# Two-layer gated mixer with adaptive norms, attention, pooling and convolution

A Trainium2 kernel in raw Bass, and a series of changes to it. Each change is traced through the code, then its result is given.

The kernel keeps the activations transposed in `X` and streams 141 weight slabs, all but slab 12 through four half-slab slots of `raw`; ACT and DVE split the slabs into upper and lower parts, except for the first 12, which PE uses unsplit. PE multiplies them into the PSUM banks, ACT and DVE evict the results, and GPSIMD clears accumulators, prepares masks and stores chunks of `X`. The modulation vectors are built in pieces: SP loads units, DVE adds them into the two rows of `acc`, and PE sums each row over partitions into `O`. The attention keys of each layer live in `KT`, a view of the upper half of `X`. Ordering across engines, and within an engine where issue order is not enough, comes from explicit counting semaphores such as `pe_half`, `z_free`, `ada_done` and `h_done`.

## The inputs

The reference program's inputs, by name, type and shape:

~~~text
x: float32 [1, 256, 2048]
c: float32 [1, 2048]
norm_g: float32 [2, 2048]
ada_w: float32 [2, 2048, 6144]
ada_b: float32 [2, 6144]
w_out: float32 [2, 2048, 2048]
ev_w_in: float32 [1, 2048, 6144]
pool_w: float32 [1, 4, 256, 256]
pool_scale: float32 [1, 1024]
moba_qn: float32 [1, 128]
moba_kn: float32 [1, 128]
od_w_in: float32 [1, 2048, 7752]
dsa_qn: float32 [1, 128]
dsa_kn: float32 [1, 128]
conv_w: float32 [1, 31, 1024]
conv_b: float32 [1, 1024]
conv_ln_g: float32 [1, 1024]
conv_ln_b: float32 [1, 1024]
~~~

## The kernel

This version passes the check below. Parts that the changes do not touch are left out, as marked.

~~~python
from contextlib import ExitStack
import concourse.bass as bass
from concourse import mybir
F32 = mybir.dt.float32
F32R = mybir.dt.float32r
ALU = mybir.AluOpType
ACT = mybir.ActivationFunctionType
AX_X = mybir.AxisListType.X
P = 128
D_MODEL = 2048
SEQ = 256
HALF = D_MODEL // 2
KC = D_MODEL // P
HC = HALF // P
QT = SEQ // P
EPS = 1e-6
BIG = 2.56e32
NEG_INF = -1e30
DSA_SEL = SEQ // 4
IDX_HEADS = 8
IDX_DIM = 64
CONV_WIDTH = 31
PAD = CONV_WIDTH - 1
KEYS = P + SEQ
U0, Q0, V0, G0, O0 = 0, 8, 24, 32, 48
AB1, QI1, KW1, Q1, V1, G1, O1 = 64, 80, 84, 85, 101, 109, 125
N_SLABS = 141
AHEAD = 2
K0, K1 = Q0 + 8, Q1 + 8
PIECE = 1024
UNITS = D_MODEL // P
GROUP = 4
FIRST = 4 * UNITS
PIECES = [("h", 0, 0), ("h", 0, 1), ("h", 0, 2), ("h", 0, 3), ("h", 1, 0), ("h", 1, 1), ("gate", 0, 0),
          ("gate", 0, 1), ("h", 1, 2), ("h", 1, 3), ("gate", 1, 0), ("gate", 1, 1)]
UNIT_RATES = ((10, 34, 2), (34, 45, 1), (45, 47, 2), (47, 48, 1), (48, 62, 2),
              (62, 70, 1), (70, 72, 2), (110, 111, 2), (112, 113, 2), (115, 117, 1), (121, 125, 1), (125, 132, 2))
H_PIECE = {0: (0, 1, 2, 3), 1: (4, 5, 8, 9)}
GATE = {0: 6, 1: 10}
WIDE = (12, 8)
UNSPLIT = WIDE[0]
C_C = 0
C_NORM = C_C + KC
C_ADAB = C_NORM + 2 * KC
C_PSC = C_ADAB + len(PIECES) * HC
C_QK = C_PSC + HC
C_CW = C_QK + 4
C_CB = C_CW + HC * CONV_WIDTH
C_LG = C_CB + HC
C_LB = C_LG + HC
N_PAR = C_LB + HC
def shift_col(layer, j):
    return HC * H_PIECE[layer][j // GROUP] + 4 * (j % GROUP // 2) + 2 + j % 2
# ... lines 54 to 71 left out
def build(nc, xT, params, pool_w, w_slabs, ada_units, x1_dram, outT):
    ctx = ExitStack()
    with ctx:
        def sb(name, shape, dt=F32):
            return ctx.enter_context(nc.sbuf_tensor(name, shape, dt))
        def sem(name):
            return ctx.enter_context(nc.semaphore(name))
# ... lines 79 to 87 left out
        X = sb("X", [P, KC, SEQ])
        V = sb("V", [P, QT, HALF])
        Y = sb("Y", [P, HC, SEQ])
        U = sb("U", [P, HC, PAD + SEQ])
        T = sb("T", [P, 2, SEQ])
        SG = sb("SG", [P, 2, SEQ])
        SP = sb("SP", [P, 2, KEYS])
        PTs = sb("PTs", [P, 2, KEYS])
        KD = sb("KD", [P, QT, P])
        D = sb("D", [P, KEYS])
        MK = sb("MK", [P, KEYS])
        DS = sb("DS", [P, 2, KEYS])
        ident = sb("ident", [P, P])
        ones = sb("ones", [P, P])
        QI = sb("QI", [P, IDX_HEADS // 2, SEQ])
        KW = sb("KW", [P, SEQ])
        KI = sb("KI", [P, SEQ])
# ... lines 105 to 114 left out
        rl = sb("rl", [P, 2, QT])
        m8 = sb("m8", [P, QT, 8])
        wi = sb("wi", [P, QT, IDX_HEADS])
        lnh = sb("lnh", [P, 2 * HC])
        qgain = sb("qgain", [P, 2])
        ksum = sb("ksum", [P, QT, HC])
        rc = sb("rc", [P, 16])
        psum = [ctx.enter_context(nc.psum_tensor(f"bank{i}", [P, 512], F32)) for i in range(8)]
        Z, S, PT, O, M, XB = psum[0:2], psum[2:4], psum[4], psum[5], psum[6], psum[7]
        VX = V[:].rearrange("p a (b t) -> p (a b) t", t=SEQ)
        KT = X[:, HC:2 * HC, :].rearrange("p a t -> p (a t)").rearrange("p (q n) -> p q n", q=QT)
        PW = V[:].rearrange("p a (b c) -> p (a b) c", c=512).rearrange("p g (k n) -> p g k n", k=2)
        poolA, poolB = (t[:].rearrange("p a b -> p (a b)")[:, 0:2 * (SEQ + 16)].rearrange("p (c t) -> p c t", c=2)
                        for t in (SP, PTs))
        par_in, x_in, pw_in = sem("par_in"), sem("x_in"), sem("pw_in")
        raw_in = [sem(f"raw_in{i}") for i in range(4)]
        y_in = [sem(f"y_in{i}") for i in range(2)]
        ada_in = [sem(f"ada_in{i}") for i in range(8)]
        hi_done = sem("hi_done")
# ... lines 134 to 180 left out
        N_TAPS = HC * CONV_WIDTH
        block = ctx.enter_context(nc.Block())
        def run(eng, w0, w1, step):
            with eng.Fori(0, (w1 - w0) // 2) as t:
                step(w0, t)
                step(w0 + 1, t)
            if (w1 - w0) % 2:
                step(w1 - 1, None)
        def now(w, t):
            return w if t is None else w + 2 * t
        def unit_slot(n):
            return n % 8 if n < FIRST else n % 4
        def unit_uses(n, t):
            uses = n // 8 + 1 if n < FIRST else FIRST // 8 + (n - FIRST) // 4 + 1
            return uses if t is None else uses + t
        def unit_at(n):
            slot = unit_slot(n)
            if slot < 4:
                return ada[:, slot, :]
            if slot < 6:
                return V[:, slot - 4, :]
            return Y[:, 4 * (slot - 6):4 * (slot - 5), :].rearrange("p a t -> p (a t)")
        def half_slot(w, half):
            return (2 * w + half) % 4
        def half_uses(w, half, t):
            n = (2 * w + half) // 4 + 1
            return n if t is None else n + t
        def x_written(eng, layer, count):
            last = (O0, O1)[layer] + count - 1
            for w in (last - 1, last):
                eng.wait_ge(z_free[w % 2], w // 2 + 2)
        def wide(s):
            return (Z[0], Z[1], S[0], S[1], PT, XB)[s // 2][:, s % 2 * SEQ:(s % 2 + 1) * SEQ]
        def flat(ap):
            return ap.rearrange("p a t -> p (a t)")
        def bank_uses(w, t):
            return w // 2 if t is None else w // 2 + t
        def spare_half(half):
            return Y[:, 4 * half:4 * half + 4, :].rearrange("p a (b n) -> p (a b) n", n=P)
        def load_spare(eng):
            eng.wait_ge(ada_done, FIRST + 4)
            for half in range(2):
                eng.dma_start(spare_half(half), w_slabs[UNSPLIT:UNSPLIT + 1, :, 8 * half:8 * half + 8, :]
                              .rearrange("a p k n -> p (a k) n")).then_inc(y_in[half], 16)
        def load_slab(eng, w, t):
            for half in range(2):
                slot = half_slot(w, half)
                if w == UNSPLIT + 2:
                    eng.wait_ge(pe_half, 2 * (w - 2) + half + 1)
                    eng.sem_inc(raw_in[slot], 16)
                elif w > UNSPLIT:
                    eng.wait_ge(lo_done, 2 * now(w, t) + half + 1)
                    if w == UNSPLIT + 1:
                        eng.wait_ge(pe_half, 2 * w + half + 1)
                elif w >= 2:
                    eng.wait_ge(pe_half, 2 * w + half + 1)
                k0 = K0 if w < V0 else K1
                if k0 <= w < k0 + HC:
                    second = (w - k0) % 2
                    k = 8 * second + 4 * half
                    eng.dma_start(raw[:, slot].rearrange("p (a k) n -> p a (k n)", a=2),
                                  w_slabs[bass.ds(now(w - second, t), 2), :, k:k + 4, :]
                                  .rearrange("a p k n -> p a (k n)")).then_inc(raw_in[slot], 16)
                    continue
                eng.dma_start(raw[:, slot], w_slabs[bass.ds(now(w, t), 1), :, 8 * half:8 * half + 8, :]
                              .rearrange("a p k n -> p (a k) n")).then_inc(raw_in[slot], 16)
        @block.sync
        def _(sp):
            sp.sem_inc(lo_done, 4 + 2 * UNSPLIT)
            sp.sem_inc(ada_done, 4)
            sp.dma_start(par[:], params).then_inc(par_in, 16)
            def load_units(n, count, t):
                for u in range(count):
                    unit = n + u if t is None else n + u + 4 * t
                    if n >= FIRST:
                        sp.wait_ge(ada_done, unit + 1)
                    elif unit >= 8:
                        sp.wait_ge(ada_done, unit - 3)
                    sp.dma_start(unit_at(n + u), ada_units[bass.ds(unit, 1)].rearrange("a p n -> p (a n)"))\
                      .then_inc(ada_in[unit_slot(n + u)], 16)
            load_units(0, 6, None)
            sp.dma_start(X[:], xT).then_inc(x_in, 16)
            load_units(6, FIRST - 6, None)
            load_slab(sp, UNSPLIT - 2, None)
            load_slab(sp, UNSPLIT - 1, None)
            load_spare(sp)
            load_units(*units_at(10), None)
            load_slab(sp, UNSPLIT + 2, None)
            load_slab(sp, UNSPLIT + 1, None)
            load_units(*units_at(11), None)
            load_units(*units_at(12), None)
            def step(w, t):
                load_slab(sp, w + AHEAD, t)
                load_units(*units_at(w), t)
# ... lines 275 to 282 left out
            for j in range(KC - 4, KC):
                w = O1 + j
                sp.wait_ge(z_free[w % 2], w // 2 + 2)
                sp.dma_start(outT[:, j:j + 1, :], X[:, j:j + 1, :]).then_inc(last_store, 16)
            sp.wait_ge(last_store, 4 * 16)
        @block.gpsimd
        def _(pool):
            n = [0]
            def own(ins):
                n[0] += 1
                ins.then_inc(pool_self, 1)
                pool.wait_ge(pool_self, n[0])
            pool.memset(acc[:, 0, :], 0.0).then_inc(acc_zero, 1)
            pool.memset(acc[:, 1, :], 0.0).then_inc(acc_zero, 1)
            pool.memset(tab[:], 1.0).then_inc(const, 1)
            pool.memset(ones[:], 1.0).then_inc(const, 1)
            own(pool.memset(ident[:], 0.0))
            pool.affine_select(out=ident[:], in_=ident[:], compare_op=ALU.not_equal, fill=1.0, base=0,
                               pattern=[[-1, P]], channel_multiplier=1).then_inc(const, 1)
            pool.memset(U[:, :, 0:PAD], 0.0).then_inc(const, 1)
            pool.iota(rc[:], pattern=[[1, 16]], base=1, channel_multiplier=0,
                      allow_small_or_imprecise_dtypes=True).then_inc(const, 1)
            for c0, c1, q0 in ((0, P, 0), (P, KEYS, P)):
                own(pool.iota(D[:, c0:c1], pattern=[[1, c1 - c0]], base=-q0, channel_multiplier=-1,
# ... lines 307 to 309 left out
            def clear(piece):
                pool.wait_ge(mod_sum, piece - 1)
                pool.memset(acc[:, piece % 2, :], 0.0).then_inc(acc_zero, 1)
            def slopes(layer, heads=range(HC)):
                mask = D if layer == 0 else MK
                for h in heads:
                    a = HC * layer + h
                    if a >= 2:
                        pool.wait_ge(s_added, a - 1)
                    pool.tensor_scalar(DS[:, a % 2, :], mask[:], 2.0 ** -(h + 1), None, ALU.mult)\
                        .then_inc(ds_ready, 1)
            def load_x(layer, m):
                src = xT if layer == 0 else x1_dram
                if m >= 2:
                    pool.wait_ge(pv_done, HC * (layer + 1))
                    out = VX[:, 4 * (m - 2):4 * (m - 1), :]
                elif layer == 0:
                    pool.wait_ge(d_ready, 4)
                    out = U[:, 4 * m:4 * (m + 1), PAD:PAD + SEQ]
                else:
                    pool.wait_ge(ln_out, HC)
                    out = U[:, 4 * m:4 * (m + 1), PAD:PAD + SEQ]
                pool.dma_start(out, src[:, 4 * m:4 * m + 4, :]).then_inc(xr_in[m], 16)
            def store_x(layer, m):
                x_written(pool, layer, 4 * (m + 1))
                pool.dma_start((x1_dram if layer == 0 else outT)[:, 4 * m:4 * m + 4, :],
                               X[:, 4 * m:4 * m + 4, :]).then_inc(store[m], 16)
            clear(2)
            clear(3)
            clear(4)
            clear(5)
            pool.dma_start(PW, pool_w).then_inc(pw_in, 16)
            clear(6)
            load_x(0, 0)
# ... lines 344 to 346 left out
            slopes(0, range(2, HC))
            load_x(0, 2)
            load_x(0, 3)
            own(pool.memset(PTs[:, 0, :], 0.0))
            for c0, c1, q0 in ((0, P, 0), (P, KEYS, P)):
                pool.affine_select(out=PTs[:, 0, c0:c1], in_=PTs[:, 0, c0:c1], compare_op=ALU.is_ge,
                                   fill=NEG_INF, base=q0, pattern=[[-1, c1 - c0]],
                                   channel_multiplier=1).then_inc(cm_ready, 1)
            clear(8)
            clear(9)
            store_x(0, 0)
            store_x(0, 1)
            clear(10)
            store_x(0, 2)
            store_x(0, 3)
            clear(11)
            pool.wait_ge(z_free[KW1 % 2], KW1 // 2 + 2)
            pool.dma_start(KI[IDX_DIM:2 * IDX_DIM, :], KW[0:IDX_DIM, :]).then_inc(ki_in, 16)
            pool.wait_ge(mask_ready, 1)
            slopes(1)
            for m in range(4):
                pool.wait_ge(store[m], 16)
            load_x(1, 2)
            load_x(1, 3)
# ... lines 371 to 374 left out
            for m in range(3):
                pool.wait_ge(store[m], 32)
        @block.scalar
        def _(act):
            act.sem_inc(pe_half, 4)
            act.sem_inc(hi_done, 2 * UNSPLIT)
            n = [0]
            def own(ins):
                n[0] += 1
                ins.then_inc(act_seq, 1)
                act.wait_ge(act_seq, n[0])
            def hi(w, t, halves=(0, 1)):
                for half in halves:
                    slot = half_slot(w, half)
                    if w == UNSPLIT:
                        act.wait_ge(y_in[half], 16)
                        act.activation(whi[:, slot], spare_half(half), ACT.Copy).then_inc(hi_done, 1)
                        continue
                    act.wait_ge(raw_in[slot], 16 * half_uses(w, half, t))
                    if w >= UNSPLIT + 2:
                        act.wait_ge(pe_half, 2 * now(w, t) + half + 1)
                    act.activation(whi[:, slot], raw[:, slot], ACT.Copy).then_inc(hi_done, 1)
            def product(w, t):
                act.wait_ge(pe_half, 2 * now(w, t) + 2 + 4)
            def root(i, cols):
                act.wait_ge(var_ready, i + 1)
                act.activation(st[:, 1, 0:cols], st[:, 0, 0:cols], ACT.Sqrt).then_inc(root_done, 1)
            def square_x(i, j):
                if i >= 2:
                    act.wait_ge(stat_done, i - 1)
                act.activation(T[:, i % 2, :], X[:, j, :], ACT.Square).then_inc(sq_done, 1)
            def full_h(chunks):
                for j in chunks:
                    col = shift_col(0, j)
                    act.wait_ge(xr_done, j + 1)
                    act.activation(X[:, j, :], X[:, j, :], ACT.Identity, bias=mod[:, col:col + 1])\
                       .then_inc(h_done, 1)
                    act.wait_ge(h_done, j + 1)
                    act.activation(hhi[:, j, :], X[:, j, :], ACT.Copy).then_inc(hhi_done, 1)
            def upper_h(layer, chunks):
                for j in chunks:
                    col = shift_col(layer, j)
                    act.wait_ge(xr_done, KC * layer + j + 1)
                    act.activation(hhi[:, j, :], X[:, j, :], ACT.Identity, bias=mod[:, col:col + 1])\
                        .then_inc(hhi_done, 1)
            def step_qk(w, t, q0, kind, layer):
                hi(w + AHEAD, t)
                evict_qk(w, t, q0, kind, layer)
            def evict_qk(w, t, q0, kind, layer):
                product(w, t)
                gain = qgain[:, layer:layer + 1] if kind == "q" else 1.0
                act.activation(X[:, bass.ds(now(w, t) - q0, 1), :].rearrange("p a t -> p (a t)"),
                               Z[w % 2][:, 0:SEQ], ACT.Copy, scale=gain)
                act.activation(T[:, w % 2, :], Z[w % 2][:, 0:SEQ], ACT.Square).then_inc(z_free[w % 2], 1)
            def evict_k(w, k0):
                pair = (w - k0) // 2
                if (w - k0) % 2:
                    product(w, None)
                    bank = Z[(k0 + pair) % 2]
                    act.activation(KT[:, :, 2 * P * pair:2 * P * (pair + 1)],
                                   bank[:].rearrange("p (a b) -> p a b", a=QT), ACT.Copy)
                    if pair:
                        b = (k0 + pair - 1) % 2
                        act.wait_ge(z_free[b], (k0 + 1 - b) // 2 + 1 + 2 * ((pair - 1) // 2 + 1))
                    for n in range(4):
                        q, h = n // 2, 2 * pair + n % 2
                        ins = act.activation(SG[:, q, n % 2 * P:(n % 2 + 1) * P], bank[:, n * P:(n + 1) * P],
                                             ACT.Square, accum_out=ksum[:, q, h:h + 1])
                    ins.then_inc(z_free[(k0 + pair) % 2], 2)
            def evict_v(w, v0, layer):
                pair = (w - v0) // 2
                if (w - v0) % 2:
                    product(w, None)
# ... lines 448 to 450 left out
            def tanh_gate(w, t, g0, layer):
                product(w, t)
                i = KC * layer + now(w, t) - g0
                if t is not None or i >= 2:
                    act.wait_ge(gated, i - 1)
                act.activation(T[:, w % 2, :], Z[w % 2][:, 0:SEQ], ACT.Tanh, scale=0.5).then_inc(tanh_done, 1)
            def round_gated(w, t, g0, layer):
                c = now(w, t) - g0
                act.wait_ge(gated, KC * layer + c + 1)
                act.activation(ghi[:, bass.ds(c, 1), :].rearrange("p a t -> p (a t)"), SG[:, w % 2, :],
                               ACT.Copy).then_inc(ghi_done, 1)
            def step_g(w, t, g0, layer):
                hi(w + AHEAD, t)
                tanh_gate(w, t, g0, layer)
                round_gated(w - 1, t, g0, layer)
            def attend(layer, i):
# ... lines 467 to 477 left out
                if 0 <= i - 1 < HC:
                    a = HC * layer + i - 1
                    act.wait_ge(pt_done, a + 1)
                    if a >= 2:
                        act.wait_ge(pv_done, a - 1)
                    act.activation(PTs[:, a % 2, :], PT[:, 0:KEYS], ACT.Copy).then_inc(pt_copied, 1)
                if 0 <= i - 2 < HC:
                    a = HC * layer + i - 2
# ... lines 486 to 494 left out
            def pool_evict(g):
                act.wait_ge(pool_mm, g + 1)
                for o in range(2):
                    j = 2 * g + o
                    act.activation(Y[:, j, :], PT[:, o * SEQ:(o + 1) * SEQ], ACT.Copy,
                                   scale=par[:, C_PSC + j:C_PSC + j + 1]).then_inc(pool_out, 1)
            def warm(func):
                act.activation(tab[:], tab[:], func)
# ... lines 503 to 511 left out
            act.wait_ge(x_in, 16)
            for j in range(KC):
                square_x(j, j)
            root(0, QT)
            act.wait_ge(ada_in[unit_slot(12)], 16 * unit_uses(12, None))
            load_slab(act, 0, None)
            load_slab(act, 1, None)
            act.wait_ge(spread, 1)
            act.activation(DS[:, 0, 0:SEQ], XB[:, 0:SEQ], ACT.Copy).then_inc(r_copied, 1)
            for g in range(3):
                full_h(range(GROUP * g, GROUP * (g + 1)))
                load_slab(act, 3 * g + 2, None)
                load_slab(act, 3 * g + 3, None)
                if g < 2:
                    load_slab(act, 3 * g + 4, None)
            full_h(range(12, 14))
            full_h(range(14, 16))
            hi(12, None)
            act.wait_ge(pe_half, 2 * WIDE[0] + 4)
            act.wait_ge(hlo_done, KC)
            for s in range(8):
                read = act.activation(U[:, s, PAD:PAD + SEQ], wide(s), ACT.Copy)
                if s < 4:
                    read.then_inc(z_free[s // 2], 3)
# ... lines 536 to 568 left out
            def square_new(j, t):
                w = O0 + j
                act.wait_ge(z_free[w % 2], bank_uses(w, t) + 2)
                act.wait_ge(stat_done, KC + now(j, t) - 1)
                act.activation(T[:, j % 2, :], flat(X[:, bass.ds(now(j, t), 1), :]), ACT.Square)\
                   .then_inc(sq_done, 1)
            def step_o0(w, t):
                hi(w + AHEAD, t, (0,))
                square_new(w - O0 - 1, t)
                hi(w + AHEAD, t, (1,))
# ... lines 579 to 626 left out
            def step_qi(w, t):
                hi(w + AHEAD, t)
                product(w, t)
                act.activation(QI[:, bass.ds(now(w, t) - QI1, 1), :].rearrange("p a t -> p (a t)"),
                               Z[w % 2][:, 0:SEQ], ACT.Copy).then_inc(z_free[w % 2], 1)
# ... lines 632 to 685 left out
        def _(pe):
# ... lines 687 to 689 left out
            def keep_warm(count, bank=PT):
                for _ in range(count):
                    mm(bank[:, 0:P], ones[:], ident[:], start=True, stop=True)
            def slab(w, t, ahi, alo, gated_last=None, between=None):
                out = Z[w % 2][:, 0:SEQ]
                pe.wait_ge(z_free[w % 2], bank_uses(w, t) + 1)
                for half in range(2):
                    s = half_slot(w, half)
                    pe.wait_ge(lo_done, 2 * now(w, t) + half + 1 + 4)
                    for k in range(8):
                        c = 8 * half + k
                        if gated_last is not None and c >= KC - 2:
                            pe.wait_ge(glo_done, gated_last - KC + c + 1)
                        mm(out, whi[:, s, k, :], ahi[:, c, :], start=(c == 0), stop=False)
                        mm(out, whi[:, s, k, :], alo[:, c, :], start=False, stop=False)
                        last = mm(out, wlo[:, s, k, :], ahi[:, c, :], start=False, stop=(c == KC - 1))
                        if between is not None and c < KC - 1:
                            between(c)
                    last.then_inc(pe_half, 1)
# ... lines 709 to 729 left out
            def wide_chunk(layer, w0, c):
# ... lines 731 to 741 left out
                for s in range(count):
# ... lines 743 to 745 left out
                    if k == 7:
                        last.then_inc(pe_half, 1)
            def unsplit_chunk(c):
                pe.wait_ge(h_done, c + 1)
                for s in range(WIDE[0]):
                    half, k = (WIDE[0] * c + s) // 8, (WIDE[0] * c + s) % 8
                    slot = half_slot(0, half)
                    if s == 0 or k == 0:
                        pe.wait_ge(raw_in[slot], 16 * half_uses(0, half, None))
                    last = mm(wide(s), raw[:, slot, k, :], X[:, c, :], start=(c == 0 and s % 2 == 0), stop=(c == KC - 1),
                              skip_group_check=True)
                    if k == 7:
                        last.then_inc(pe_half, 1)
            def slab_h(w, t):
                slab(w, t, hhi, hlo)
            def slab_g(w, t):
                slab(w, t, ghi, glo)
            def by_token(bank, chunk, first, last):
                for q in range(QT):
                    ins = mm(bank[:, q:q + 1], chunk[:, q * P:(q + 1) * P], ones[:, 0:1],
                             start=(first and q == 0), stop=last, skip_group_check=True)
                return ins
            def x_stat(i, runtime=None):
                pe.wait_ge(sq_done, (i if runtime is None else runtime) + 1)
                by_token(M, T[:, i % 2, :], i % KC == 0, i % KC == KC - 1).then_inc(stat_done, 1)
            def spread_token(i):
                pe.wait_ge(diag_ready, i + 1)
                for q in range(QT):
                    ins = mm(XB[:, q * P:(q + 1) * P], ones[:], KD[:, q, :], start=True, stop=True)
                ins.then_inc(spread, 1)
            def reduce_part(p, j, half=False):
                if j == 0 and not half:
                    pe.wait_ge(ada_done, UNITS * (p + 1) + 4)
                    if p >= 1:
                        pe.wait_ge(mod_done, p)
                    if p >= 6:
                        pe.wait_ge(o_copied, HC if p < 10 else 2 * HC)
                ins = mm(O[:, j:j + 1], acc[:, p % 2, j * P:(j + 1) * P], ones[:, 0:1], start=True, stop=True)
                if j == HC - 1:
                    ins.then_inc(mod_sum, 1)
                return ins
            def reduce_piece(p):
                for j in range(HC):
                    reduce_part(p, j)
            def with_piece(p):
                return lambda c: c < HC and reduce_part(p, c)
# ... lines 792 to 808 left out
            def slab_v(w, v0, keys=False):
                pair, second = (w - v0) // 2, (w - v0) % 2
                b = (v0 + pair) % 2
                bank = Z[b]
                if not second:
                    pe.wait_ge(z_free[b], (v0 + 1 - b) // 2 + 1 + 2 * (pair // 2))
                for half in range(2):
                    s = half_slot(w, half)
                    pe.wait_ge(lo_done, 2 * w + half + 1 + 4)
                    for k in range(4):
                        c = 8 * second + 4 * half + k
                        upper, lower = flat(whi[:, s, 2 * k:2 * k + 2, :]), flat(wlo[:, s, 2 * k:2 * k + 2, :])
                        if keys:
                            upper, lower = (x[:, s].rearrange("p (a k) n -> p a k n", a=2)[:, :, k, :]
                                            for x in (whi, wlo))
                        for q in range(QT):
                            out, tokens = bank[:, q * SEQ:(q + 1) * SEQ], slice(q * P, (q + 1) * P)
                            if keys:
                                out = out.rearrange("p (a n) -> p a n", a=2)
                            mm(out, hhi[:, c, tokens], upper, start=(c == 0 and q == 0), stop=False,
                               skip_group_check=True)
                            mm(out, hlo[:, c, tokens], upper, start=False, stop=False, skip_group_check=True)
                            last = mm(out, hhi[:, c, tokens], lower, start=False, stop=(c == KC - 1),
                                      skip_group_check=True)
                    last.then_inc(pe_half, 1)
            def attend(layer, v0, w):
                i = w - v0 - 3
                if 0 <= i + 1 < HC:
                    a = HC * layer + i + 1
                    pe.wait_ge(kdiag, a + 1)
                    if a:
                        pe.wait_ge(kmul, a)
                    for q in range(QT):
                        ins = nc.tensor.transpose(M[:, q * P:(q + 1) * P], KD[:, q, :], ident[:])
                    ins.then_inc(kb_done, 1)
                if 0 <= i < HC:
                    a = HC * layer + i
                    pe.wait_ge(kmul, a + 1)
                    if i == 0:
                        pe.wait_ge(s_read, 4 * (layer + 1))
                    if a >= 2:
                        pe.wait_ge(s_added, a - 1)
                    keys = KT[:, :, i * P:(i + 1) * P]
                    mm(S[a % 2][:, 0:P], X[:, i, 0:P], keys[:, 0, :], start=True, stop=True)
                    mm(S[a % 2][:, P:KEYS].rearrange("p (a n) -> p a n", a=2), X[:, i, P:SEQ], keys,
                       start=True, stop=True)\
                        .then_inc(scored, 1)
                if 0 <= i - 1 < HC:
                    a = HC * layer + i - 1
                    pe.wait_ge(p_scaled, 2 * (a + 1))
                    if a:
                        pe.wait_ge(pt_copied, a)
                    else:
                        pe.wait_ge(pool_out, HC)
                    for keys in range(0, KEYS, P):
                        ins = nc.tensor.transpose(PT[:, keys:keys + P], SP[:, a % 2, keys:keys + P], ident[:])
                    ins.then_inc(pt_done, 1)
                if 0 <= i - 2 < HC:
                    a, h = HC * layer + i - 2, i - 2
                    pe.wait_ge(pt_copied, a + 1)
                    b = (v0 + h // 2) % 2
                    pe.wait_ge(z_free[b], (v0 + 1 - b) // 2 + 1 + 2 * (h // 4 + 1))
                    pe.wait_ge(mod_done, 6 if layer == 0 else 10)
                    if a:
                        pe.wait_ge(o_copied, a)
                    mm(O[:, 0:SEQ], V[:, 0, h * P:(h + 1) * P], PTs[:, a % 2, 0:SEQ], start=True, stop=False)
                    mm(O[:, P:SEQ], V[:, 1, h * P:(h + 1) * P], PTs[:, a % 2, SEQ:KEYS],
                       start=False, stop=True).then_inc(pv_done, 1)
            def logits(hh):
                c, p0 = hh // 2, IDX_DIM * (hh % 2)
                keys = KW if p0 == 0 else KI
                if hh == 0:
                    pe.wait_ge(z_free[KW1 % 2], KW1 // 2 + 2)
                    pe.wait_ge(s_read, 8)
                if hh == 1:
                    pe.wait_ge(ki_in, 16)
                if hh >= 2:
                    pe.wait_ge(relu, hh - 1)
                mm(S[hh % 2][:, 0:P], QI[p0:p0 + IDX_DIM, c, 0:P], keys[p0:p0 + IDX_DIM, 0:P],
                   start=True, stop=True)
                mm(S[hh % 2][:, P:KEYS], QI[p0:p0 + IDX_DIM, c, P:SEQ], keys[p0:p0 + IDX_DIM, :],
                   start=True, stop=True).then_inc(logit, 1)
            pe.wait_ge(const, 3)
            for i in range(KC):
                x_stat(i)
            for p in range(3):
                if p:
                    pe.wait_ge(ada_done, UNITS * p + 14 + 4)
                reduce_piece(p)
                if p == 0:
                    spread_token(0)
                keep_warm(6, M)
                for c in range(GROUP * p, GROUP * (p + 1)):
                    if c == 11:
                        pe.wait_ge(ada_done, UNITS * 3 + 8 + 4)
                        pe.wait_ge(mod_done, 3)
                        for j in range(4):
                            ins = reduce_part(3, j, half=True)
                        ins.then_inc(half_sum, 1)
                    unsplit_chunk(c)
            unsplit_chunk(12)
            unsplit_chunk(13)
            pe.wait_ge(ada_done, UNITS * 4 + 4)
            for j in range(4, HC):
                reduce_part(3, j)
            keep_warm(6, M)
            unsplit_chunk(14)
            unsplit_chunk(15)
            def slab_stat(q0):
                def step(w, t):
                    slab_h(w, t)
                    qk_stats(w - 1, t, q0)
                return step
# ... lines 922 to 949 left out
                    pool_product(3)
                attend(0, V0, w)
            run(pe, 37, 42, slab_h)
            slab(42, None, hhi, hlo, between=with_piece(6))
            run(pe, 43, O0, slab_h)
            pe.wait_ge(glo_done, KC - 2)
            slab(48, None, ghi, glo, KC)
            slab_g(49, None)
            slab(50, None, ghi, glo, between=with_piece(7))
            x_stat(KC)
            slab_g(51, None)
            x_stat(KC + 1)
            def slab_x(w, t):
                slab_g(w, t)
                x_stat(KC + w - O0 - 2, runtime=KC + now(w, t) - O0 - 2)
            run(pe, 52, 56, slab_x)
            slab_x(56, None)
            slab_x(57, None)
            run(pe, 58, AB1, slab_x)
            x_stat(2 * KC - 2)
            for j in range(4):
                reduce_part(8, j)
            x_stat(2 * KC - 1)
            for j in range(4, HC):
                reduce_part(8, j)
            keep_warm(4)
            spread_token(1)
            keep_warm(6)
# ... lines 978 to 1023 left out
        def _(dve):
            n = [0]
            def seq(ins):
                n[0] += 1
                ins.then_inc(dve_seq, 1)
            def settle():
                dve.wait_ge(dve_seq, n[0])
            def lo(w, t, halves=(0, 1)):
                for half in halves:
                    s = half_slot(w, half)
                    dve.wait_ge(hi_done, 2 * now(w, t) + half + 1)
                    source = spare_half(half) if w == UNSPLIT else raw[:, s]
                    dve.tensor_tensor(wlo[:, s], source, whi[:, s].bitcast(F32), ALU.subtract)\
                        .then_inc(lo_done, 1)
            def add_units(first, count, t):
                for u in range(count):
                    unit = first + u if t is None else first + u + 4 * t
                    p = first // UNITS
                    k = unit - UNITS * p
                    dve.wait_ge(ada_in[unit_slot(first + u)], 16 * unit_uses(first + u, t))
                    dve.wait_ge(ada_done, unit + 4)
                    dve.scalar_tensor_tensor(acc[:, p % 2, :], unit_at(first + u), cact[:, bass.ds(k, 1)],
                                             acc[:, p % 2, :], ALU.mult, ALU.add).then_inc(ada_done, 1)
            def units(w, t):
                first, count = units_at(w)
                if count:
                    if t is None and first % UNITS == 0:
                        dve.wait_ge(acc_zero, first // UNITS + 1)
                    add_units(first, count, t)
            def half_units(first, count):
                for unit in range(first, first + count):
                    u, p, half = unit % UNITS, unit // UNITS, PIECE // 2
                    out = acc[:, p % 2, PIECE // 2 * (u // 8):PIECE // 2 * (u // 8 + 1)]
                    k = 2 * (u % 8)
                    dve.wait_ge(ada_in[unit_slot(unit)], 16 * unit_uses(unit, None))
                    dve.wait_ge(ada_done, unit + 4)
                    seq(dve.scalar_tensor_tensor(out, unit_at(unit)[:, 0:half], cact[:, k:k + 1], out,
                                                 ALU.mult, ALU.add))
                    settle()
                    dve.scalar_tensor_tensor(out, unit_at(unit)[:, half:], cact[:, k + 1:k + 2], out,
                                             ALU.mult, ALU.add).then_inc(ada_done, 1)
            def keep_cols(p, c0, c1):
                return dve.tensor_tensor(mod[:, p * HC + c0:p * HC + c1], O[:, c0:c1],
                                         par[:, C_ADAB + p * HC + c0:C_ADAB + p * HC + c1], ALU.add)
            def keep_piece(p, first=0):
                dve.wait_ge(mod_sum, p + 1)
                keep_cols(p, first, HC).then_inc(mod_done, 1)
            def gain_cols(layer, g, h0, h1):
                p, j = H_PIECE[layer][g], GROUP * g + 2 * h0
# ... lines 1073 to 1077 left out
            def make_gain(layer, g, h0=0):
                dve.wait_ge(mod_done, H_PIECE[layer][g] + 1)
                gain_cols(layer, g, h0, 2).then_inc(gain_ready, 1)
            def rsqrt(i, cols, src, count, keys=None):
                a, s, r, y = (st[:, k, 0:cols] for k in (0, 1, 2, 3))
                if keys is not None:
# ... lines 1084 to 1086 left out
                    settle()
                dve.tensor_scalar(a, src, 1.0 / count, EPS, ALU.mult, ALU.add).then_inc(var_ready, 1)
                a = st[:, 0, 0:cols]
                dve.wait_ge(root_done, i + 1)
# ... lines 1091 to 1094 left out
                seq(dve.scalar_tensor_tensor(st[:, 4, 0:cols], y, -0.5, a, ALU.mult, ALU.mult))
                settle()
                seq(dve.scalar_tensor_tensor(rr[:, 0:cols], st[:, 4, 0:cols], 1.5, r, ALU.add, ALU.mult))
                settle()
            def token_diag():
                for q in range(QT):
                    ins = dve.tensor_scalar(KD[:, q, :], ident[:], rr[:, q:q + 1], None, ALU.mult)
                ins.then_inc(diag_ready, 1)
            def norm_x(layer, j):
                if layer or j not in (12, 13):
                    dve.wait_ge(gain_ready, 4 * layer + j // GROUP + 1)
                if layer and j % 4 == 0:
                    dve.wait_ge(store[j // 4], 16)
                factors = (DS[:, 0, 0:SEQ], XB[:, 0:SEQ])[layer]
                dve.scalar_tensor_tensor(X[:, j, :], X[:, j, :], hgain[:, j:j + 1], factors,
                                         ALU.mult, ALU.mult).then_inc(xr_done, 1)
            def lower_h(layer, j):
                col = shift_col(layer, j)
                dve.wait_ge(xr_done, KC * layer + j + 1)
# ... lines 1114 to 1118 left out
                dve.scalar_tensor_tensor(hlo[:, j, :], X[:, j, :], mod[:, col:col + 1],
                                         hhi[:, j, :].bitcast(F32), ALU.add, ALU.subtract).then_inc(hlo_done, 1)
            def make_h(layer, chunks, lead=2):
                for i in range(len(chunks) + lead):
# ... lines 1123 to 1126 left out
            def gate(w, t, g0, layer):
# ... lines 1128 to 1132 left out
                dve.scalar_tensor_tensor(SG[:, w % 2, :], T[:, w % 2, :], 1.0, Z[w % 2][:, 0:SEQ],
                                         ALU.add, ALU.mult).then_inc(z_free[w % 2], 1)
                if src is X and t is None:
                    dve.wait_ge(o_copied, i + 1 - HC * (1 + layer) if layer == 0 else HC + (w - g0) + 1)
# ... lines 1137 to 1145 left out
            def add_x(w, t, o0, layer):
                j = now(w, t) - o0
                second, seg = (w - o0) // HC, (w - o0) % HC
                dve.wait_ge(pe_half, 2 * now(w, t) + 2 + 4)
                gcol = GATE[layer] * HC
                seg = seg if t is None else seg + 2 * t
                x = VX[:, bass.ds(seg, 1), :] if second else U[:, bass.ds(seg, 1), PAD:PAD + SEQ]
                out, factor = flat(X[:, bass.ds(j, 1), :]), mod[:, bass.ds(gcol + j, 1)]
                if layer == 1:
                    seq(dve.scalar_tensor_tensor(out, Z[w % 2][:, 0:SEQ], factor, flat(x), ALU.mult, ALU.add))
                    settle()
                    dve.scalar_tensor_tensor(out, Z[w % 2][:, SEQ:2 * SEQ], factor, out,
                                             ALU.mult, ALU.add).then_inc(z_free[w % 2], 1)
                    return
                dve.scalar_tensor_tensor(out, Z[w % 2][:, 0:SEQ], factor, flat(x),
                                         ALU.mult, ALU.add).then_inc(z_free[w % 2], 1)
            def pool_branch(g):
                win = 2 ** (g + 1)
# ... lines 1164 to 1218 left out
            def a0(layer, i):
                return HC * layer + i
# ... lines 1221 to 1296 left out
            def plain(w, t):
                lo(w + AHEAD, t, (0,))
                units(w, t)
                lo(w + AHEAD, t, (1,))
# ... lines 1301 to 1340 left out
            def step_g(g0, layer):
                def step(w, t):
                    plain(w, t)
                    split_gated(w - 1, t, g0, layer)
                    gate(w, t, g0, layer)
                return step
# ... lines 1347 to 1409 left out
            def conv_silu(w):
                for j in range(2 * (w - 116), 2 * (w - 115)):
                    dve.wait_ge(ln_act, j + 1)
                    dve.scalar_tensor_tensor(Y[:, j, :], U[:, j, 0:SEQ], 1.0, Y[:, j, :],
                                             ALU.add, ALU.mult).then_inc(ln_out, 1)
# ... lines 1415 to 1426 left out
            def second_layer_step(w):
                if w < V1:
                    plain(w, None)
                else:
                    attention_step(w, V1, G1, 1)
# ... lines 1432 to 1512 left out
def kernel(**inputs):
# ... lines 1514 to 1516 left out
    def slabs(w):
        k, n = w.shape
        return w.reshape(k // P, P, n // P, P).transpose(2, 1, 0, 3)
    def cols(v):
        return v.reshape(-1, P).T
# ... lines 1522 to 1533 left out
    def by_token(v):
        return v.reshape(HC // 2, 2, P, KC, P).transpose(0, 2, 3, 1, 4).reshape(HC // 2, P, 2, KC, P)\
            .transpose(0, 2, 1, 3, 4).reshape(HC, P, KC, P)
    def wide(first):
        return first.transpose(2, 0, 1, 3).reshape(len(first), KC, P, P).transpose(0, 2, 1, 3)
# ... lines 1539 to 1548 left out
    def two_rows(units):
        return units.reshape(UNITS // 2, 2, P, 2, PIECE // 2).transpose(3, 0, 2, 1, 4).reshape(UNITS, P, PIECE)
# ... lines 1551 to 1568 left out
    args = [nc.dram_tensor(name, a.shape, F32, kind="ExternalInput").ap() for name, a in arrays.items()]
    args.append(nc.dram_tensor("x1_dram", (P, KC, SEQ), F32, kind="Internal").ap())
    args.append(nc.dram_tensor("outT", (P, KC, SEQ), F32, kind="ExternalOutput").ap())
# ... lines 1572 to 1576 left out
~~~

## The check

Each version is built for the chip and then run in the instruction-level simulator with its race detector on. The run must end, and the outputs must be finite and agree with the reference within bounds. A version can fail by a data race (a PSUM bank conflict among them), a semaphore race, a deadlock, NaN or inf, wrong values, a read of memory that it has not written, or a refusal by the build. The simulator fills memory that was never written with NaN and refuses most reads of bytes that still belong to an earlier tile.

## Change 1, to the kernel above

~~~diff
--- before.py
+++ after.py
@@ -518,12 +518,10 @@
             load_slab(act, 1, None)
             act.wait_ge(spread, 1)
             act.activation(DS[:, 0, 0:SEQ], XB[:, 0:SEQ], ACT.Copy).then_inc(r_copied, 1)
-            for g in range(3):
-                full_h(range(GROUP * g, GROUP * (g + 1)))
-                load_slab(act, 3 * g + 2, None)
-                load_slab(act, 3 * g + 3, None)
-                if g < 2:
-                    load_slab(act, 3 * g + 4, None)
+            for c0, c1, slabs in ((0, 2, (2,)), (2, 4, (3, 4)), (4, 8, (5, 6)), (8, 10, (7,)), (10, 12, (8, 9))):
+                full_h(range(c0, c1))
+                for w in slabs:
+                    load_slab(act, w, None)
             full_h(range(12, 14))
             full_h(range(14, 16))
             hi(12, None)
~~~

On ACT, the `full_h` calls for chunks 0 to 11 are split into five groups instead of three, with the `load_slab` calls for slabs 2 to 9 spread between them in unchanged order. Two things are to be checked: whether every `pe_half` count awaited in `load_slab` can be reached from the `h_done` increments already issued, and whether each `raw` half is refilled only after `unsplit_chunk` has read it.

`act.sem_inc(pe_half, 4)` starts the count at 4, and `load_slab` awaits `2 * w + half + 1`, so the second half of slab w needs 2w - 2 releases by PE. `unsplit_chunk` reads 12 tiles per chunk and releases a half at every eighth tile. Slabs 2 to 9 therefore need 2, 3, 4, 6, 7, 8, 10 and 11 chunks. At their calls `h_done` has been raised 2, 4, 4, 8, 8, 10, 12 and 12 times.

Those chunks read only earlier slabs: chunk 10 ends at tile 131, which is half 16, slab 8. The reductions before chunks 4 and 8 feed the `gain_ready` counts that `norm_x` awaits for those chunks, so PE has passed them. Piece 3's half precedes chunk 11, which no slab here needs.

Half n goes to slot n % 4 and waits for n - 3 releases, which ends with half n - 4, the slot's previous content. The release sits on a matmul, and the Trainium skill's TensorE page says matmuls complete in program order, so the reads are over before each refill.

Verdict: it passes the check.

Result: the version passed the check.

## Change 2, to the kernel above

~~~diff
--- before.py
+++ after.py
@@ -433,9 +433,6 @@
                     bank = Z[(k0 + pair) % 2]
                     act.activation(KT[:, :, 2 * P * pair:2 * P * (pair + 1)],
                                    bank[:].rearrange("p (a b) -> p a b", a=QT), ACT.Copy)
-                    if pair:
-                        b = (k0 + pair - 1) % 2
-                        act.wait_ge(z_free[b], (k0 + 1 - b) // 2 + 1 + 2 * ((pair - 1) // 2 + 1))
                     for n in range(4):
                         q, h = n // 2, 2 * pair + n % 2
                         ins = act.activation(SG[:, q, n % 2 * P:(n % 2 + 1) * P], bank[:, n * P:(n + 1) * P],
~~~

In `evict_k`, the wait on the previous pair's `z_free` count, which stood before the four `ACT.Square` activations into `SG`, is removed. Two things are to be checked: whether one pair's writes to `SG` are ordered after the previous pair's writes without that wait, and whether the remaining `z_free` waits cover every access to the `Z` banks and `ksum`.

On each odd key slab `evict_k` issues four squares that cover all of `SG`, so pair 1 rewrites the bytes of pair 0. The wait left before them is `product(w, None)`, on PE's `pe_half`. In layer 0 `k0` is 16: pair 0 uses `Z[0]` and pair 1 uses `Z[1]`. PE's `slab_v` opens pair 1 after `z_free[1]` reaches 9, while pair 0's last square raises `z_free[0]`. PE first needs that count, 11 on `z_free[0]`, when it opens pair 2. Pair 1's product can thus be complete while pair 0's squares are unfinished.

ACT's queue gives issue order only; the Trainium skill's VectorE page reports a ScalarE accumulator output read stale by the next op without a semaphore.

The banks stay covered, since 11 on `z_free[0]` is reached only through the increment of 2 on pair 0's fourth square. `ksum` uses column `h = 2 * pair + n % 2`, so pairs write different columns. `SG[:, 0, 0:P]`, however, is written by pair 0 and then by pair 1 with no wait between them that covers pair 0's squares, which is a data race.

Verdict: it fails with a data race.

Result: the version failed with a data race.

~~~text
RaceCondition: Single-core race (core 0)
WRITE(SG) without proper synchronization with prior op WRITE(SG) which is Activation instruction #121, but this WRITE is only synchronized with Activation instructions through #119.
Prior Instruction I-1379 : ACT Activation out=[dt.float32@SG_set:[[512, 128], [1, 128]], dt.float32@ksum_set:[[16, 128], [1, 1]]] in=[dt.float32@bank0_set:[[512, 128], [1, 128]], 0, 1, 0] func=ActivationFunctionType.Square 
Current Instruction I-1400 : ACT Activation out=[dt.float32@SG_set:[[512, 128], [1, 128]], dt.float32@ksum_set+2:[[16, 128], [1, 1]]] in=[dt.float32@bank1_set:[[512, 128], [1, 128]], 0, 1, 0] func=ActivationFunctionType.Square 
~~~

## Change 3, to the kernel above

~~~diff
--- before.py
+++ after.py
@@ -884,10 +884,8 @@
                     pe.wait_ge(ki_in, 16)
                 if hh >= 2:
                     pe.wait_ge(relu, hh - 1)
-                mm(S[hh % 2][:, 0:P], QI[p0:p0 + IDX_DIM, c, 0:P], keys[p0:p0 + IDX_DIM, 0:P],
-                   start=True, stop=True)
-                mm(S[hh % 2][:, P:KEYS], QI[p0:p0 + IDX_DIM, c, P:SEQ], keys[p0:p0 + IDX_DIM, :],
-                   start=True, stop=True).then_inc(logit, 1)
+                mm(S[hh % 2][:, 0:P], QI[:, c, 0:P], keys[:, 0:P], start=True, stop=True)
+                mm(S[hh % 2][:, P:KEYS], QI[:, c, P:SEQ], keys[:], start=True, stop=True).then_inc(logit, 1)
             pe.wait_ge(const, 3)
             for i in range(KC):
                 x_stat(i)
~~~

In `logits`, both matmuls now contract over all 128 partitions of `QI` and of `KW` or `KI`, instead of the 64 belonging to one head. Two things are to be checked: whether the added rows of `KW` and `KI` contribute zero to each head's product, and whether all 128 rows of both buffers are written, and those writes awaited, before the matmuls read them.

`QI[:, c, :]` holds two heads: the lines before the change take rows 0 to 63 for even `hh` and rows 64 to 127 for odd `hh`, through `c, p0 = hh // 2, IDX_DIM * (hh % 2)`. With 128 rows, head 0's product also adds head 1's query rows times rows 64 to 127 of `KW`. Where those key rows are written, what they hold decides values only, and values are compared after the run has ended.

`KI` is filled by `pool.dma_start(KI[IDX_DIM:2 * IDX_DIM, :], KW[0:IDX_DIM, :]).then_inc(ki_in, 16)`. Its destination is rows 64 to 127, over all 256 columns. `logits(1)` has `p0` = 64, so `keys` is `KI`, and PE awaits 16 on `ki_in`, which is this one transfer. The unchanged operand `keys[p0:p0 + IDX_DIM, 0:P]` named exactly the rows that it writes.

The new operand `keys[:, 0:P]` names partitions 0 to 127. The awaited transfer supplies 64 of them, and rows 0 to 63 still hold the simulator's fill. The first matmul for `hh` = 1 therefore reads memory that was never written, before any output can be compared.

Verdict: it reads memory that it has not written, or goes out of bounds.

Result: the version read memory that it had not written, or went out of bounds.

~~~text
RuntimeError: Attempt to read data for sbuf tensor KI (id: 30) accessed memory that's partially uninitialized
~~~

## Change 4, on top of change 1

~~~diff
--- before.py
+++ after.py
@@ -121,6 +121,7 @@
         rc = sb("rc", [P, 16])
         psum = [ctx.enter_context(nc.psum_tensor(f"bank{i}", [P, 512], F32)) for i in range(8)]
         Z, S, PT, O, M, XB = psum[0:2], psum[2:4], psum[4], psum[5], psum[6], psum[7]
+        squares = SP[:, 0, 0:SEQ]
         VX = V[:].rearrange("p a (b t) -> p (a b) t", t=SEQ)
         KT = X[:, HC:2 * HC, :].rearrange("p a t -> p (a t)").rearrange("p (q n) -> p q n", q=QT)
         PW = V[:].rearrange("p a (b c) -> p (a b) c", c=512).rearrange("p g (k n) -> p g k n", k=2)
@@ -260,7 +261,17 @@
                       .then_inc(ada_in[unit_slot(n + u)], 16)
             load_units(0, 6, None)
             sp.dma_start(X[:], xT).then_inc(x_in, 16)
-            load_units(6, FIRST - 6, None)
+            def load_halves(p):
+                for n in range(UNITS):
+                    unit, half, u = UNITS * p + n, n // 8, n % 8
+                    sp.wait_ge(ada_done, unit - 3)
+                    sp.dma_start(unit_at(unit).rearrange("p (a n) -> p a n", a=2),
+                                 ada_units[UNITS * p + 2 * u:UNITS * p + 2 * u + 2, :,
+                                           PIECE // 2 * half:PIECE // 2 * (half + 1)]
+                                 .rearrange("a p n -> p a n")).then_inc(ada_in[unit_slot(unit)], 16)
+            load_units(6, 2 * UNITS - 6, None)
+            load_halves(2)
+            load_units(3 * UNITS, UNITS, None)
             load_slab(sp, UNSPLIT - 2, None)
             load_slab(sp, UNSPLIT - 1, None)
             load_spare(sp)
@@ -330,6 +341,13 @@
                     pool.wait_ge(ln_out, HC)
                     out = U[:, 4 * m:4 * (m + 1), PAD:PAD + SEQ]
                 pool.dma_start(out, src[:, 4 * m:4 * m + 4, :]).then_inc(xr_in[m], 16)
+            def add_square(j):
+                pool.wait_ge(sq_done, KC + j + 1)
+                if j == 0:
+                    own(pool.tensor_copy(squares, T[:, 0, :]))
+                else:
+                    own(pool.tensor_tensor(squares, squares, T[:, j % 2, :], ALU.add))
+                pool.sem_inc(stat_done, 1)
             def store_x(layer, m):
                 x_written(pool, layer, 4 * (m + 1))
                 pool.dma_start((x1_dram if layer == 0 else outT)[:, 4 * m:4 * m + 4, :],
@@ -353,11 +371,15 @@
                                    fill=NEG_INF, base=q0, pattern=[[-1, c1 - c0]],
                                    channel_multiplier=1).then_inc(cm_ready, 1)
             clear(8)
+            pool.wait_ge(pt_done, HC)
+            add_square(0)
+            add_square(1)
             clear(9)
-            store_x(0, 0)
-            store_x(0, 1)
+            for m in range(3):
+                for j in range(4 * m + 2, 4 * m + 6):
+                    add_square(j)
+                store_x(0, m)
             clear(10)
-            store_x(0, 2)
             store_x(0, 3)
             clear(11)
             pool.wait_ge(z_free[KW1 % 2], KW1 // 2 + 2)
@@ -889,21 +911,27 @@
             pe.wait_ge(const, 3)
             for i in range(KC):
                 x_stat(i)
-            for p in range(3):
-                if p:
-                    pe.wait_ge(ada_done, UNITS * p + 14 + 4)
-                reduce_piece(p)
-                if p == 0:
-                    spread_token(0)
-                keep_warm(6, M)
-                for c in range(GROUP * p, GROUP * (p + 1)):
-                    if c == 11:
-                        pe.wait_ge(ada_done, UNITS * 3 + 8 + 4)
-                        pe.wait_ge(mod_done, 3)
-                        for j in range(4):
-                            ins = reduce_part(3, j, half=True)
-                        ins.then_inc(half_sum, 1)
-                    unsplit_chunk(c)
+            halved = (2, 3)
+            def reduce_half(p, half):
+                pe.wait_ge(ada_done, UNITS * p + 8 * (half + 1) + 4)
+                if not half:
+                    pe.wait_ge(mod_done, p)
+                for j in range(4 * half, 4 * half + 4):
+                    ins = reduce_part(p, j, half=True)
+                if not half:
+                    ins.then_inc(half_sum, 1)
+            for c in range(12):
+                p = c // GROUP
+                if c % GROUP == 0 and p not in halved:
+                    reduce_piece(p)
+                    if p == 0:
+                        spread_token(0)
+                    keep_warm(6, M)
+                if c % GROUP == GROUP - 1 and p + 1 in halved:
+                    reduce_half(p + 1, 0)
+                if c % GROUP == 1 and p in halved:
+                    reduce_half(p, 1)
+                unsplit_chunk(c)
             unsplit_chunk(12)
             unsplit_chunk(13)
             pe.wait_ge(ada_done, UNITS * 4 + 4)
@@ -954,16 +982,9 @@
             slab(48, None, ghi, glo, KC)
             slab_g(49, None)
             slab(50, None, ghi, glo, between=with_piece(7))
-            x_stat(KC)
-            slab_g(51, None)
-            x_stat(KC + 1)
-            def slab_x(w, t):
-                slab_g(w, t)
-                x_stat(KC + w - O0 - 2, runtime=KC + now(w, t) - O0 - 2)
-            run(pe, 52, 56, slab_x)
-            slab_x(56, None)
-            slab_x(57, None)
-            run(pe, 58, AB1, slab_x)
+            run(pe, 51, AB1, slab_g)
+            pe.wait_ge(stat_done, 2 * KC - 2)
+            by_token(M, squares, True, False)
             x_stat(2 * KC - 2)
             for j in range(4):
                 reduce_part(8, j)
@@ -1099,7 +1120,7 @@
                     ins = dve.tensor_scalar(KD[:, q, :], ident[:], rr[:, q:q + 1], None, ALU.mult)
                 ins.then_inc(diag_ready, 1)
             def norm_x(layer, j):
-                if layer or j not in (12, 13):
+                if layer or j not in (8, 9, 12, 13):
                     dve.wait_ge(gain_ready, 4 * layer + j // GROUP + 1)
                 if layer and j % 4 == 0:
                     dve.wait_ge(store[j // 4], 16)
~~~

Piece 2 is loaded and reduced in column halves, and GPSIMD sums fourteen squared chunks into `squares` in place of per-chunk `x_stat` calls. Two things are to be checked: whether DVE's accumulation into `acc` and its `half_sum` and gain waits match piece 2's halves, and whether `stat_done`, `sq_done` and `pt_done` order every access to `T` and `SP[:, 0, :]`.

`load_halves(2)` fills units 32 to 39 with the first 512 columns of two entries of `ada_units` each, and 40 to 47 with the last 512. The only DVE line in the diff is in `norm_x`, whose exemption covered only piece 3's chunks 12 and 13 before, so piece 2 is still added as whole rows: `add_units` writes `acc[:, p % 2, :]`, 1024 columns, for each unit. `reduce_half(2, 0)` awaits `ada_done` >= 32 + 8 + 4 = 44 and reads `acc[:, 0, 0:512]`. Units 40 and 41 await 44 and 45 and write those same columns; PE does not await 52 until the second half. The read and these writes are unordered, a data race on `acc`.

Adding half-rows as whole rows also gives wrong sums, but that shows only at the final comparison. `half_sum` is now raised for both pieces, with no DVE wait on it altered.

The other place holds. `pt_done` >= 8 ends layer 0's transposes of `SP` before `squares` is written. `add_square(j)` awaits `sq_done` >= 17 + j, `square_new` awaits `stat_done` >= 15 + j before reusing `T`, and PE awaits 30 before reading `squares`.

Verdict: it fails with a data race.

Result: the version failed with a data race.

~~~text
RaceCondition: Single-core race (core 0)
READ(acc) without proper synchronization with prior op WRITE(acc) which is DVE instruction #73, but this READ is only synchronized with DVE instructions through #71.
Prior Instruction I-8667 : DVE TensorScalarPtr wait:S[ada_done]>=45 out=[dt.float32@acc_set:[[2048, 128], [1, 1024]]] in=[dt.float32@ada_set+1024:[[4096, 128], [1, 1024]], dt.float32@cact_set+9:[[16, 128], [1, 1]], dt.float32@acc_set:[[2048, 128], [1, 1024]]] op0=AluOpType.mult reverse0=False op1=AluOpType.add reverse1=False apply_transpose=False is_tensor_scalar_addr=False is_scalar_tensor_tensor=True is_tensor_tensor_scan=False negate_second_output=False  update:S[ada_done]++1
[cut]
~~~
